# A change to a kernel

A Trainium2 kernel in raw Bass. Each change is traced through the code before it is run; then its result is given, and at the end why.

## The inputs

From the reference program:

~~~python
D_MODEL = 2048
BATCH = 1
SEQ = 256
DEPTH = 1
DEC_BATCH = 8
DEC_SEQ = 1
PAST_LEN = 2048
PAGE_SIZE = 128
A_GROUPS = 8
A_GROUP_DIM = D_MODEL // 16
A_WIDTH = A_GROUPS * A_GROUP_DIM
CHUNK = 128
B_HEADS = 8
B_HEAD_K = 128
B_HEAD_V = D_MODEL // 16
B_KW = B_HEADS * B_HEAD_K
B_VW = B_HEADS * B_HEAD_V
HGRN_CHUNK = 64
N_EXPERTS = 16
N_EXPERT_GROUPS = 4
EXPERTS_PER_GROUP = N_EXPERTS // N_EXPERT_GROUPS
TOP_K = 2
D_FF = D_MODEL // 2
ALPHA = (2.0 * DEPTH) ** 0.25
BETA = (8.0 * DEPTH) ** -0.25
LN_EPS = 1e-5
IN_COLS = 2 * A_WIDTH + 2 * B_KW + 2 * B_VW + 2 * D_MODEL
kernel_name = "hybrid_sgu_hgrn2_grouped_moe_deepnorm_step"
_drawn_inputs = setup_inputs
def setup_inputs(seed: int = 0) -> dict:
    key = jax.random.key(seed)
    ks = jax.random.split(key, 24)
    f32 = jnp.float32
    def nrm(k, shape, scale):
        return scale * jax.random.normal(k, shape, f32)
    return {
        "x_prompt": nrm(ks[0], (BATCH, SEQ, D_MODEL), 1.0),
        "x_sample": nrm(ks[1], (DEC_BATCH, DEC_SEQ, D_MODEL), 1.0),
        "state_hgrn": nrm(ks[2], (DEPTH, DEC_BATCH, B_HEADS, B_HEAD_K, B_HEAD_V), 0.5),
        "w_in": nrm(ks[3], (DEPTH, D_MODEL, IN_COLS), D_MODEL ** -0.5),
        "sgu_ln_g": 1.0 + nrm(ks[4], (DEPTH, A_WIDTH), 0.02),
        "sgu_ln_b": nrm(ks[5], (DEPTH, A_WIDTH), 0.02),
        "w_s": nrm(ks[6], (DEPTH, A_GROUPS, CHUNK, CHUNK), CHUNK ** -0.5),
        "b_s": 1.0 + nrm(ks[7], (DEPTH, A_GROUPS, CHUNK), 0.1),
        "lb_logits": nrm(ks[8], (DEPTH, B_KW), 0.5),
        "hgrn_norm_g": 1.0 + nrm(ks[9], (DEPTH, B_VW), 0.02),
        "w_out_a": nrm(ks[10], (DEPTH, A_WIDTH, D_MODEL), BETA * A_WIDTH ** -0.5),
        "w_out_b": nrm(ks[11], (DEPTH, B_VW, D_MODEL), BETA * B_VW ** -0.5),
        "w_o": nrm(ks[12], (DEPTH, D_MODEL, D_MODEL), BETA * D_MODEL ** -0.5),
        "ln1_g": 1.0 + nrm(ks[13], (DEPTH, D_MODEL), 0.02),
        "ln1_b": nrm(ks[14], (DEPTH, D_MODEL), 0.02),
        "router_w": nrm(ks[15], (D_MODEL, N_EXPERTS), D_MODEL ** -0.5),
        "router_b": nrm(ks[16], (N_EXPERTS,), 0.01),
        "w_gate": nrm(ks[17], (DEPTH, N_EXPERTS, D_MODEL, D_FF), D_MODEL ** -0.5),
        "w_up": nrm(ks[18], (DEPTH, N_EXPERTS, D_MODEL, D_FF), D_MODEL ** -0.5),
        "w_down": nrm(ks[19], (DEPTH, N_EXPERTS, D_FF, D_MODEL), BETA * D_FF ** -0.5),
        "ln2_g": 1.0 + nrm(ks[20], (DEPTH, D_MODEL), 0.02),
        "ln2_b": nrm(ks[21], (DEPTH, D_MODEL), 0.02),
    }
def setup_inputs(seed=0):
    import zlib
    import numpy as np
    out = dict(_drawn_inputs(seed))
    spreads = {}
    factors = {'sgu_ln_g': 22.142,
     'sgu_ln_b': 21.312,
     'hgrn_norm_g': 23.339,
     'ln2_g': 23.55,
     'ln2_b': 22.71,
     'router_b': 2.805,
     'b_s': 4.107}
    for name, (base, spread) in spreads.items():
        noise = np.random.default_rng([zlib.crc32(name.encode()), seed]).standard_normal(out[name].shape)
        drawn = base * np.exp(spread * noise) if base else spread * noise
        out[name] = __import__('jax').numpy.asarray(drawn.astype(out[name].dtype))
    for name, factor in factors.items():
        out[name] = (out[name] * factor).astype(out[name].dtype)
    return out
~~~

## The kernel

This version passes the check below. Parts that the changes do not touch are left out, as marked.

~~~python
from contextlib import ExitStack
import numpy as np
import concourse.bass as bass
from concourse import mybir
F32 = mybir.dt.float32
F32R = mybir.dt.float32r
I32 = mybir.dt.int32
ALU = mybir.AluOpType
ACT = mybir.ActivationFunctionType
AX = mybir.AxisListType
P = 128
D = 2048
NP_ = 256
NS = 8
T = NP_ + NS
KD = D // P
H = 8
# ... lines 18 to 33 left out
N_IN = 80
N_OUT = 32
Q_OUT = N_OUT // 2
QUANTA = N_IN + Q_OUT + KD
QW = KD * P
UNITS = 24
W_FREE = 0
# ... lines 41 to 46 stand in the diff
CHUNKS = len(CUTS) - 1
KEEP_WARM = 20
FIRST = 3
BLK = 32
NEAR = 6
def start_of(name):
# ... lines 53 to 61 left out
def build(nc, x_t, w_in, ws_t, w00, b_s, lng, lnb, lbl, normg, state, woa, wob, wo, ln1g, ln1b, rw, rb,
          wg, wu, wd, ln2g, ln2b, y, st_p, st_s, v_s):
    with ExitStack() as ctx:
        def sem(name):
            return ctx.enter_context(nc.semaphore(name))
# ... lines 67 to 97 left out
        def hi_of(q):
            if FIRST <= q < FIRST + 2:
                return w_early[q - FIRST][:, :]
            return w_hi[q % 3 if q < N_IN + Q_OUT else q % 2]
        raw_early = reg_uv[:, 2 * HT:2 * HT + QW]
        lo_early = parts("lo_early", [P, QW], uv_b + 4 * 2 * HT)
        first_raw = low_words[:, 0:FIRST * QW].rearrange("p (k n) -> p k n", k=KD)
        lo_first = parts("lo_first", [P, FIRST * QW], low_b)[:, :].rearrange("p (k n) -> p k n", k=KD)
        def raw_of(q):
            return raw_early if q == FIRST + 1 else raw_w[q % 4]
        def lo_of(q):
            return lo_early[:, :] if q == FIRST + 1 else w_lo[q % 4][:, :]
        def chunk(buf, c):
# ... lines 111 to 118 stand in the diff
        x_hi = parts("x_hi", [P, KD, T], xt_b)
        y_parts = parts("y_parts", [P, 2, 2, H, T], high_b)
        m_hi = parts("m_hi", [P, KD, T], pk_b)
        m_lo = parts("m_lo", [P, KD, T], qg_b)
        def fm(region, at, tiles):
            return region[:, at:at + tiles * T].rearrange("p (k t) -> p k t", t=T)
        vi = fm(reg_uv, 0, H)
        z = reg_uv[:, HT:HT + H * NP_].rearrange("p (k t) -> p k t", t=NP_)
# ... lines 127 to 131 left out
        qf = fm(reg_qg, 0, H)
        gf = fm(reg_qg, HT, H)
        raw_x = fm(reg_uv, 0, KD)
        up = high[:, :, :].rearrange("p a b -> p (a b)")
        scum = up[:, 0:2048].rearrange("p (k t) -> p k t", t=NP_)
        sc = up[:, 2048:4096].rearrange("p (h a t) -> p h a t", a=2, t=P)
        scx = up[:, 4096:5120].rearrange("p (h t) -> p h t", t=P)
        itm = up[:, 5120:8192].rearrange("p (a c) -> p a c", c=W)
        vtm = up[:, 8192:11264].rearrange("p (a c) -> p a c", c=W)
        wsm = up[:, 11264:12288].rearrange("p (g t) -> p g t", t=P)
        mask = up[:, 12288:13312].rearrange("p (l t) -> p l t", t=P)
        near_mask = up[:, 13056:13056 + NEAR * BLK].rearrange("p (l t) -> p l t", t=BLK)
        near = up[:, 4096:4096 + 2 * H * BLK].rearrange("p (h a t) -> p h a t", a=2, t=BLK)
# ... lines 145 to 150 stand in the diff
        v_dram = nc.dram_tensor("sample_v", [H, NS, P], F32, kind="Internal").ap()
        x1 = reg_uv[:, 3 * HT - 3 * D:3 * HT].rearrange("p (a c) -> p a c", c=D)
        gain_rows = reg_uv[:, 0:P]
        gain_fm = reg_uv[:, P:P + 2 * KD].rearrange("p (a k) -> p a k", a=2)
        def natural(tt, rows, c):
            return x1[rows, tt, 512 * c:512 * c + 512].rearrange("t (w p) -> t p w", w=4)
# ... lines 157 to 178 left out
        ident, _ = place("ident", [P, P])
        ones, _ = place("ones", [P, P])
        before = reg_qg[:, 2 * D:2 * D + P]
# ... lines 182 to 184 left out
        def take(n):
            a = at[0]
            at[0] += n
            return small[:, a:a + n]
        eps = take(1)
        lbw = take(4 * H).rearrange("p (a h) -> p a h", h=H)
        omlb = take(H)
        ngain = take(H)
        w00b = take(H)
        stat = take(90).rearrange("p (a n s) -> p a n s", a=3, s=6)
        mv = take(3 * 4).rearrange("p (a s) -> p a s", s=4)
        nm = take(3)
        spare = take(3)
        iota_far = take(CAP)
        iota_i = take(CAP).bitcast(I32)
        order = take(EG * EG).rearrange("p (e f) -> p e f", f=EG)
        ecol = take(E)
        b64 = take(4)
        valid = take(3)
        fqk = take(3 * H * NS).rearrange("p (a h b) -> p a h b", a=3, b=NS)
# ... lines 205 to 215 stand in the diff
        def rtake(n):
            a = rat[0]
            rat[0] += n
            return rt[:, a:a + n]
        def t3(n=E):
            return rtake(3 * n).rearrange("p (a e) -> p a e", a=3)
        rw_fm, rwb = (up[:, 15360 + KD * E * a:15360 + KD * E * (a + 1)].rearrange("p (k e) -> p k e", e=E) for a in range(2))
        ln1_fm = up[:, 15360 + 2 * KD * E:15360 + 2 * KD * E + 2 * KD].rearrange("p (a k) -> p a k", a=2)
        rwg = pick[:, 0:2, :, :].rearrange("p a b s -> p (a b s)").rearrange("p (k e) -> p k e", e=E)
        wsum, bsum, rbw = (low_end[:, E * a:E * (a + 1)] for a in range(3))
        lg_fm = rtake(T)
# ... lines 227 to 250 left out
        psum = [ctx.enter_context(nc.psum_tensor(f"bank{b}", [P, 512], F32)) for b in range(8)]
        x_in = [sem(f"x_in{q}") for q in range(CHUNKS - 1)]; side_in = sem("side_in"); par_in = sem("par_in"); ws_ready = sem("ws_ready"); ln1_in = sem("ln1_in"); router_in = sem("router_in")
        landed = [sem(f"landed{s}") for s in range(8)]
        w_used = sem("w_used"); once_in = {7: sem("once_in7"), 9: sem("once_in9")}
        x_in.append(once_in[7])
        first_in = [sem(f"first_in{c}") for c in range(CHUNKS - 1)] + [once_in[9]]; first_hi = sem("first_hi"); first_lo = sem("first_lo")
        raw_in = [sem(f"raw_in{s}") for s in range(4)]; hi_ready = sem("hi_ready"); lo_ready = sem("lo_ready")
        xh_ready = sem("xh_ready"); xl_ready = sem("xl_ready"); yh_ready = sem("yh_ready"); yl_ready = sem("yl_ready")
        m_sum = sem("m_sum"); mh_ready = sem("mh_ready"); ml_ready = sem("ml_ready"); x_again_in = sem("x_again_in")
        consts = sem("consts"); warm = sem("warm"); pool_chain = sem("pool_chain")
        gemm = sem("gemm"); act_evac = sem("act_evac"); dve_evac = sem("dve_evac")
        lb_exp = sem("lb_exp"); lb_sub = sem("lb_sub")
        f_ready = sem("f_ready"); logf = sem("logf"); k_ready = sem("k_ready")
        i_tr = sem("i_tr"); i_ev = sem("i_ev"); v_tr = sem("v_tr"); v_ev = sem("v_ev")
# ... lines 265 to 271 stand in the diff
        upper_free = sem("upper_free"); outs = sem("outs"); vs_out = sem("vs_out")
        h_tr = sem("h_tr"); h_ev = sem("h_ev"); l_var = sem("l_var"); l_std = sem("l_std"); l_shift = sem("l_shift"); x1_ready = sem("x1_ready"); res_mm = sem("res_mm"); res_ev = sem("res_ev")
        rw_ready = sem("rw_ready"); sums_mm = sem("sums_mm"); sums_ready = sem("sums_ready"); raw_mm = sem("raw_mm"); raw_ev = sem("raw_ev"); lg_mm = sem("lg_mm"); r_max = sem("r_max"); r_exp = sem("r_exp")
        sel_ready = sem("sel_ready"); rank_mm = sem("rank_mm"); count_mm = sem("count_mm"); plan_ready = sem("plan_ready")
        picked = sem("picked"); g_mm = sem("g_mm"); g_ev = sem("g_ev")
# ... lines 277 to 283 stand in the diff
        LEVEL_AT = [I0 + 4, V0 + 1, V0 + 5, V0 + 10, V0 + 15, V0 + 18, V0 + 21, V0 + 24]
        KFIN_AT, STATE_AT = GA0 + 2, GA0 + 4
        SAMPLE_AT = STATE_AT + 1
        PROD_AT = SAMPLE_AT + 2
        OUT_AT = PROD_AT + 2
        assert PROD_AT + H <= GB0
        SGU_AT = OUT_AT + H - 1
# ... lines 291 to 295 left out
        def _(sp):
            for c in range(CHUNKS):
                col = TILE_COL[0] * P
                sp.dma_start(first_raw[:, CUTS[c]:CUTS[c + 1], :], w_in[P * CUTS[c]:P * CUTS[c + 1], col:col + FIRST * P].rearrange("(k p) n -> p k n", p=P)).then_inc(first_in[c], 16)
# ... lines 300 to 303 left out
            def first_unit(m):
                sp.dma_start(ring_slot(first_slot(m)), weights((0, 1), m)).then_inc(landed[first_slot(m)], 16)
            def once_unit(m):
                sp.dma_start(once[m], weights((0, 1), m)).then_inc(once_in[m], 16)
            for q in range(FIRST, QUANTA):
                if q >= FIRST + 2:
                    sp.wait_ge(gemm, max(FIRST, tiles_done(q - 4)))
                if q < N_IN:
                    col = TILE_COL[q] * P
                    src, kk = w_in[:, col:col + P], KD
                elif q < N_IN + Q_OUT:
                    j = (q - N_IN) // 2
                    src, kk = (woa, wob)[(q - N_IN) % 2][:, 2 * P * j:2 * P * (j + 1)], H
# ... lines 317 to 328 stand in the diff
                if j >= 4 and j % 2 == 0 and j <= 12:
                    sp.wait_ge(gemm, N_IN + N_OUT)
                    first_unit(j // 2 - 2)
            for m in (5, 6, 8):
                sp.wait_ge(gemm, N_IN + N_OUT + KD - {5: 2, 6: 1, 8: 0}[m])
                first_unit(m)
            sp.wait_ge(raw_mm, 1)
            once_unit(7)
            once_unit(9)
            def expert_pair(i, experts, first=False, last=False):
                for m in range(ONCE if first else 0, UNITS):
# ... lines 340 to 343 left out
                    sp.wait_ge(w_used, i * UNITS + (W_FREE + m - back + 1))
                    if last and m >= UNITS - 4:
                        q = m % 4
                        src = wd[experts[1], :, 512 * q:512 * q + 512].rearrange("(k p) n -> p k n", p=P)
                        if m < UNITS - 1:
                            sp.dma_start(by_block(ring_slot(s)), src).then_inc(landed[s], 16)
                        else:
                            sp.dma_start(by_block(ring_slot(s))[:, 0:4, :], src[:, 0:4, :]).then_inc(landed[s], 16)
                            sp.dma_start(by_block(ring_slot(s))[:, 4:8, :], src[:, 4:8, :]).then_inc(half_in, 16)
                    else:
                        sp.dma_start(ring_slot(s), weights(experts, m)).then_inc(landed[s], 16)
# ... lines 355 to 358 left out
            sp.wait_ge(plan_ready, 1)
            pairs = sp.value_load(plan[0:1, 0:1], min_val=0, max_val=NOVP)
            with sp.If(pairs > 0):
                sp.wait_ge(gain_ev, 4)
                sp.wait_ge(xg_ready, 7)
# ... lines 364 to 367 left out
            sp.wait_ge(w_used, pairs * UNITS + ((NPAIR - 1) * UNITS + W_FREE + 19))
            for a, par in enumerate((ln2g, ln2b)):
                for nn in range(4):
                    sp.dma_start(ln2q[32 * nn:32 * nn + 32, a, :], par[512 * nn:512 * nn + 512].partition_broadcast(32)).then_inc(ln2q_in, 16)
            def store(tt, c, made):
                sp.wait_ge(ya_ready if tt else y_ready, made)
                sp.dma_start(y[P * tt:P * tt + P, 512 * c:512 * c + 512], acc[:, tt, 512 * c:512 * c + 512]).then_inc(y_out, 16)
# ... lines 375 to 382 left out
            sp.wait_ge(ys_ready, 1)
            for nn in range(2):
                sp.dma_start(y[2 * P:2 * P + NS, 512 * nn:512 * nn + 512], acc_s[32 * nn:32 * nn + NS, :]).then_inc(y_out, 16)
            sp.wait_ge(y_out, 16 * 12)
        @block.gpsimd
        def _(pool):
            n = [0]
            def link(ins):
                n[0] += 1
                ins.then_inc(pool_chain, 1)
                pool.wait_ge(pool_chain, n[0])
# ... lines 394 to 412 left out
            pool.nop().then_inc(consts, 1)
            pool.wait_ge(xl_ready, CHUNKS)
# ... lines 415 to 427 left out
            pool.nop().then_inc(ws_ready, 1)
# ... lines 429 to 431 left out
            with nc.allow_non_contiguous_dma("sample rows"):
                pool.dma_start(v_dram.rearrange("h b v -> b h v"), itm[0:NS, 2, :].rearrange("b (h v) -> b h v", v=P)).then_inc(v_out, 16)
# ... lines 434 to 439 left out
            def load_state(h):
                pool.dma_start(s0b[h % 4], state[:, h].rearrange("b k v -> k b v")).then_inc(s0_in[h % 4], 16)
            for h in range(H):
# ... lines 443 to 450 left out
                pool.wait_ge(s_new, h + 1)
                if h + 2 < H:
                    load_v(h + 2)
                pool.wait_ge(s_q, h + 1)
                pool.dma_start(st_s[:, h].rearrange("b k v -> k b v"), s0b[a]).then_inc(s_out[a], 16)
                if h == 4:
                    pool.wait_ge(v_ln, 3)
                    pool.dma_start(v_s, vtm[0:NS, 2, :]).then_inc(vs_out, 16)
                if 1 <= h and h + 3 < H:
                    pool.wait_ge(s_out[(h - 1) % 4], 16)
# ... lines 461 to 482 left out
            pool.nop().then_inc(quarter_ready, 1)
            pool.wait_ge(hid_ready, 2 * NPAIR - 1)
            for c in range(4):
                for a, par in enumerate((ln2g, ln2b)):
                    pool.dma_start(ln2_rows[32 * c + a:32 * c + a + 1, :], par[512 * c:512 * c + 512].unsqueeze(0)).then_inc(rows_in, 16)
            pool.wait_ge(outs, 16)
            pool.wait_ge(vs_out, 16)
            for a in range(4):
                pool.wait_ge(s_out[a], 16 * 2)
        @block.tensor
        def _(pe):
            def gemm_tile(n, hi, lo, of_hi, of_lo):
                if n >= 4:
                    p = n - 4
                    if p < N_IN:
                        pe.wait_ge(act_evac, p + 1)
                    else:
# ... lines 500 to 507 stand in the diff
                    pe.matmul(out, hi[k], of_hi[:, k, :], start=(k == 0), stop=False)
                    pe.matmul(out, hi[k], of_lo[:, k, :], start=False, stop=False)
                    mm = pe.matmul(out, lo[k], of_hi[:, k, :], start=False, stop=(k == kk - 1))
                mm.then_inc(gemm, 1)
            def transposes(done, src, batch, evacuated):
                if batch:
                    pe.wait_ge(evacuated, 3)
                for tt in range(2):
                    for j in range(4):
                        mm = pe.transpose(psum[4 + tt][:, P * j:P * (j + 1)], src[:, 4 * batch + j, P * tt:P * tt + P], ident[:, :])
                    mm.then_inc(done, 1)
                for j in range(4):
                    mm = pe.matmul(psum[6][32 * j:32 * j + NS, 0:P], src[:, 4 * batch + j, 2 * P:2 * P + NS], ident[:, :], start=True, stop=True)
                mm.then_inc(done, 1)
            def level(lv):
# ... lines 523 to 552 left out
                for h in range(H):
                    for tt in range(2):
                        for j in range(P // BLK):
                            rows, at_t = slice(BLK * j, BLK * j + BLK), P * tt + BLK * j
                            at_col = BLK * (2 * h + tt)
# ... lines 558 to 569 left out
            def side(n):
# ... lines 571 to 600 left out
                if SAMPLE_AT <= n < SAMPLE_AT + H:
                    h = n - SAMPLE_AT
                    b = psum[4]
                    if h:
                        pe.wait_ge(o_ev, h)
# ... lines 606 to 614 left out
                if n == SGU_AT + 1:
                    pe.wait_ge(v_ln, 3)
                    pe.wait_ge(o_ev, 9)
# ... lines 618 to 620 left out
                if SGU_AT <= n < SGU_AT + 4:
                    for g in (2 * (n - SGU_AT), 2 * (n - SGU_AT) + 1):
# ... lines 623 to 625 left out
                        else:
                            pe.wait_ge(o_ev, 8)
                            pe.wait_ge(s_qe, 8)
# ... lines 629 to 634 left out
                if NORM_AT <= n < NORM_AT + 2:
                    for h in range(4 * (n - NORM_AT), 4 * (n - NORM_AT) + 4):
                        b = psum[4 + h % 4]
                        if h >= 4:
                            pe.wait_ge(n_std, h - 3)
                        else:
                            pe.wait_ge(sgu_ev, 9)
                            pe.wait_ge(o_sq, 1)
                        pe.matmul(b[:, 0:T], ones[:, :], osq[:, h, :], start=True, stop=True).then_inc(n_mm, 1)
            def sample_products(h):
# ... lines 645 to 664 stand in the diff
                pe.matmul(psum[7][:, 0:P], ones[:, :], ones[:, :], start=True, stop=True)
            for c in range(CHUNKS):
                for n in range(FIRST):
                    out = psum[n][:, 0:T]
                    hi, lo = hi_of(n).rearrange("p (k n) -> p k n", k=KD), lo_first[:, :, P * n:P * n + P]
                    if n == 0:
                        pe.wait_ge(xl_ready, c + 1)
                    pe.wait_ge(first_lo, FIRST * c + n + 1)
# ... lines 673 to 676 left out
                    if c == CHUNKS - 1:
# ... lines 678 to 726 left out
            pe.wait_ge(half_stats, 1)
# ... lines 728 to 831 left out
            def scatter_first(i, done):
                if done == 1:
# ... lines 834 to 836 left out
                    for nn in range(4):
# ... lines 838 to 840 left out
                        if nn >= 2:
                            mm.then_inc(early_mm, 1)
                elif 2 <= done < 6:
                    tt, two = divmod(done - 2, 2)
                    pe.wait_ge(early_ev, 2 * (done - 2) + 1)
                    for half in range(2):
                        rows = slice(64 * half, 64 * half + 64)
                        pe.matmul(psum[6 + half][:, :], (pick_t, pick_swap)[half][rows, P * tt:P * tt + P], ob[rows, 512 * two:512 * two + 512], start=True, stop=True).then_inc(early_mm, 1)
# ... lines 849 to 872 left out
            def down_last(i):
                pe.wait_ge(rows_in, 16 * 8)
                pe.wait_ge(pick_ev, i + 1)
                pe.wait_ge(early_ev, 9)
                gain_out().then_inc(gain_mm, 1)
# ... lines 878 to 885 left out
                for c in range(4):
                    if c >= 2:
                        pe.wait_ge(lob_act, c - 1)
                        pe.wait_ge(lob_dve, c - 1)
                    wt = by_block(unit(i, 20 + c))
                    for k in range(8):
                        if c == 3 and k == 4:
                            pe.wait_ge(half_in, 32)
# ... lines 894 to 905 left out
            def scatter_last(i, c):
                if c < 3:
                    pe.wait_ge(lob_act, c + 1)
                    pe.wait_ge(lob_dve, c + 1)
# ... lines 910 to 912 left out
                if c == 0:
                    pe.wait_ge(gain_ev, 4)
# ... lines 915 to 959 left out
            def sample_average(n):
                pe.wait_ge(s_part, n + 1)
                pe.matmul(psum[0][:, n:n + 1], quarter, mv[:, 2, n:n + 1], start=True, stop=True).then_inc(s_avg, 1)
            def norm_bank(tt, c):
                return psum[(0, 1, 2, 4)[c] if tt == 0 else (3, 6, 7, 5)[c]]
            def carried(c, ready):
                pe.wait_ge(xg_ready, ready)
                pe.matmul(norm_bank(1, c)[:, :], ident[:, :], scaled_acc[:, 1, 512 * c:512 * c + 512], start=True, stop=False)
            def shifted(tt, c):
                rows = slice(32 * c, 32 * c + 2)
                pe.matmul(norm_bank(tt, c)[:, :], shift_rows[rows, P * tt:P * tt + P], ln2_rows[rows, :], start=(tt == 0), stop=True).then_inc(rank_two, 1)
            def last_norm(made):
# ... lines 972 to 976 left out
                pe.wait_ge(shift_ready, 1)
# ... lines 978 to 981 left out
                mm.then_inc(shift_mm, 1)
                fill(2)
                pe.wait_ge(shift_ev, 1)
# ... lines 985 to 992 left out
                pe.wait_ge(quarter_ready, 1)
                pe.wait_ge(y_ready, 1)
# ... lines 995 to 1003 left out
            with pe.Else():
# ... lines 1005 to 1008 left out
                gain_out().then_inc(gain_mm, 1)
                last_norm(7)
        @block.scalar
        def _(act):
# ... lines 1013 to 1018 left out
            def hi_part(q):
                if q < QUANTA:
                    if q >= FIRST + 2:
                        ahead = 3 if q < N_IN + Q_OUT + 2 else 2
                        act.wait_ge(gemm, tiles_done(q - ahead))
                    act.wait_ge(raw_in[q % 4], 16 * raw_count(q))
                    act.copy(hi_of(q), raw_of(q)).then_inc(hi_ready, 1)
# ... lines 1026 to 1033 stand in the diff
                act.copy(x_hi[:, part, :], raw_x[:, part, :]).then_inc(xh_ready, 1)
# ... lines 1035 to 1044 stand in the diff
                    act.wait_ge(lvl_mm, 4 * (lv + 1))
                    act.wait_ge(lvl_up, lv)
                else:
                    act.wait_ge(logf, 1)
                    act.wait_ge(zeroed, 1)
                h = 1 << lv
# ... lines 1051 to 1054 left out
            dest = {"q": qf, "i": vi, "v": vi, "u": u, "g": gf, "ga": ga, "gb": gb}
            for n in range(N_IN):
                name, j = evac_of[n]
                act.wait_ge(gemm, n + 1)
                src = psum[n % 4][:, 0:T]
                if name == "f":
                    act.activation(pcum[:, j, :], src, ACT.Sigmoid)
                    act.activation(kf[:, j, :], src, ACT.Sigmoid, scale=-1.0).then_inc(act_evac, 1)
                else:
# ... lines 1064 to 1071 left out
                    if name == "gb" and j == 0:
                        act.wait_ge(s_new, 8)
                        act.wait_ge(s_out[0], 32)
                        act.wait_ge(s_out[1], 32)
                    act.activation(dest[name][:, j, :], src, func[name]).then_inc(act_evac, 1)
                if PROD_AT < n <= PROD_AT + H:
                    h = n - PROD_AT - 1
# ... lines 1079 to 1085 stand in the diff
                    act.wait_ge(consts, 1)
                    act.wait_ge(lb_sub, 1)
                    act.activation(lbw[:, 1, :], lbw[:, 1, :], ACT.Exp).then_inc(lb_exp, 1)
                if name == "q" and j == 3:
                    act.wait_ge(f_ready, 1)
                    act.activation(pcum[:, :, 0:NP_], pcum[:, :, 0:NP_], ACT.Ln).then_inc(logf, 1)
# ... lines 1092 to 1104 left out
                if n == SGU_AT + 2:
                    act.wait_ge(o_ev, 9)
                    act.activation(osq[:, :, :], qf[:, :, :], ACT.Square).then_inc(o_sq, 1)
                if NORM_AT <= n < NORM_AT + 2:
                    for h in range(4 * (n - NORM_AT), 4 * (n - NORM_AT) + 4):
                        act.wait_ge(n_mm, h + 1)
                        act.activation(ostd[:, h, :], psum[4 + h % 4][:, 0:T], ACT.Sqrt, bias=eps, scale=1.0 / P).then_inc(n_std, 1)
                if n == Y_AT:
                    act.wait_ge(upper_free, 1)
                    for br, src in ((0, u), (1, qf)):
                        act.copy(y_parts[:, br, 0, :, :], src).then_inc(yh_ready, 1)
            for r in range(Q_OUT):
                if r + 3 < Q_OUT + 2:
                    hi_part(N_IN + r + 3)
                if r % 2 == 1:
                    act.wait_ge(m_sum, r // 2 + 1)
                    act.copy(m_hi[:, r - 1:r + 1, :], gb[:, r - 1:r + 1, :]).then_inc(mh_ready, 1)
# ... lines 1122 to 1125 left out
            act.copy(lg_fm, psum[7][:, 0:T]).then_inc(raw_ev, 1)
# ... lines 1127 to 1141 left out
            def pair(i, last=False):
                for a in range(2):
# ... lines 1144 to 1149 left out
                    act.copy(hidt.rearrange("p j f s -> p (j f s)"), psum[2 * a][:, :]).then_inc(hid_ev, 1)
                    if a == 0:
# ... lines 1152 to 1154 left out
                        act.copy(pick_t, psum[7][:, 0:2 * P + 32]).then_inc(pick_ev, 1)
                    if last and a:
                        act.wait_ge(gain_mm, 1)
                        for c in range(4):
                            act.copy(ln2_gain[:, 512 * c:512 * c + 512], psum[c if c < 2 else 4 + c][:, :]).then_inc(gain_ev, 1)
                        act.activation(spare[:, 2:3], eps, ACT.Sqrt)
                        for c in range(4):
                            act.wait_ge(w_used, i * UNITS + (W_FREE + 20 + c + 1))
                            act.copy(ob[0:64, 256 * c:256 * c + 256], psum[4 + c % 2][0:64, 0:256]).then_inc(lob_act if c < 3 else ob_act, 1)
                    else:
                        act.wait_ge(w_used, i * UNITS + (W_FREE + (13, 24)[a]))
                        if last:
                            act.copy(ob[:, 0:512], psum[4][:, :]).then_inc(ob_act, 1)
                        else:
                            act.copy(ob[64 * a:64 * a + 64, 0:512], psum[4][0:64, :])
                            act.copy(ob[64 * a:64 * a + 64, 512:1024], psum[4][64:128, :]).then_inc(ob_act, 1)
# ... lines 1171 to 1175 left out
            with act.If(pairs > 0):
                with act.Fori(0, pairs) as j:
                    pair(j + NPAIR)
                act.wait_ge(gain_mm, 2)
                for c in range(4):
                    act.copy(ln2_gain[:, 512 * c:512 * c + 512], psum[c if c < 2 else 4 + c][:, :]).then_inc(gain_ev, 1)
                act.wait_ge(again, 3)
            act.wait_ge(l_var, 3)
            act.activation(mv[:, 0:2, 2], mv[:, 0:2, 1], ACT.Sqrt, bias=eps).then_inc(l_std, 1)
            act.wait_ge(shift_mm, 1)
            act.copy(shift_rows[0:98, :], psum[0][0:98, 0:2 * P]).then_inc(shift_ev, 1)
            def scaled(c, made):
                act.wait_ge(rank_two, made)
                act.activation(acc[:, 1, 512 * c:512 * c + 512], psum[(3, 6, 7, 5)[c]][:, :], ACT.Identity, scale=mv[:, 1, 3:4]).then_inc(ya_ready, 1)
# ... lines 1190 to 1195 left out
            act.wait_ge(ys_ready, 1)
            for nn in range(2, 4):
                act.dma_start(y[2 * P:2 * P + NS, 512 * nn:512 * nn + 512], acc_s[32 * nn:32 * nn + NS, :]).then_inc(y_out, 16)
        @block.vector
        def _(dve):
            chain = [0]
            def link(ins):
                chain[0] += 1
                ins.then_inc(dve_chain, 1)
                dve.wait_ge(dve_chain, chain[0])
            def lo_to(q_end):
                while lo_next[0] <= min(q_end, QUANTA - 1):
                    q = lo_next[0]
# ... lines 1209 to 1215 stand in the diff
                part = slice(CUTS[c], CUTS[c + 1])
                dve.wait_ge(xh_ready, c + 1)
                dve.tensor_tensor(x_lo[:, part, :], raw_x[:, part, :], x_hi[:, part, :].bitcast(F32), ALU.subtract).then_inc(xl_ready, 1)
# ... lines 1219 to 1228 stand in the diff
            dve.tensor_tensor(lbw[:, 1, :], lbw[:, 0, :], lbw[:, 0, :], ALU.subtract).then_inc(lb_sub, 1)
            dve.wait_ge(lb_exp, 1)
# ... lines 1231 to 1239 stand in the diff
            link(dve.tensor_tensor(lbw[:, 3, :], lbw[:, 2, :], lbw[:, 2, :], ALU.subtract))
            link(dve.tensor_scalar(omlb, lbw[:, 3, :], -1.0, 1.0, ALU.mult, ALU.add))
            for h in range(H):
                lo_to(h + 2)
                dve.wait_ge(act_evac, h + 1)
# ... lines 1245 to 1247 left out
            link(dve.tensor_copy(fqk[:, 0, :, :], pcum[:, :, NP_:T]))
            dve.tensor_copy(fqk[:, 2, :, :], kf[:, :, NP_:T]).then_inc(f_ready, 1)
            lo_to(17)
            dve.wait_ge(act_evac, 16)
            dve.tensor_copy(fqk[:, 1, :, :], qf[:, :, NP_:T]).then_inc(k_ready, 1)
            def evac_tm(tr, ev, dst, batch):
                for tt in range(2):
                    dve.wait_ge(tr, 3 * batch + tt + 1)
                    dve.tensor_copy(dst[:, tt, 512 * batch:512 * batch + 512], psum[4 + tt][:, :]).then_inc(ev, 1)
                dve.wait_ge(tr, 3 * batch + 3)
                for j in range(4):
                    at_col = 512 * batch + P * j
# ... lines 1260 to 1322 left out
            for tt in range(3):
# ... lines 1324 to 1330 left out
                link(dve.tensor_scalar(row, row, mv[0:m, tt, 0:1], mv[0:m, tt, 3:4], ALU.subtract, ALU.mult))
# ... lines 1332 to 1335 left out
            lo_to(KFIN_AT + 1)
            dve.wait_ge(lvl_exp, 17)
            dve.tensor_tensor(z, z, kf[:, :, 0:NP_], ALU.mult).then_inc(kf_ev, 1)
            lo_to(KFIN_AT + 2)
            dve.wait_ge(kf_tr, 4)
            for r in range(4):
                dve.tensor_copy(ktm[:, r // 2, 512 * (r % 2):512 * (r % 2) + 512], psum[4 + r][:, :]).then_inc(kf_ev, 1)
            lo_to(STATE_AT + 2)
            dve.wait_ge(st_mm, 1)
# ... lines 1345 to 1350 stand in the diff
                link(dve.tensor_tensor(s0b[a], s0b[a], fqk[:, 0, h, :].unsqueeze(2).broadcast_to([P, NS, P]), ALU.mult))
# ... lines 1352 to 1365 stand in the diff
                lo_to(SGU_AT + g // 2 + 2)
                dve.wait_ge(sgu_mm, g + 1)
                link(dve.tensor_tensor(b, b, bsb[:, g:g + 1, :].broadcast_to([P, 2, P]), ALU.add))
                ug = u[:, g, 0:NP_].rearrange("p (a t) -> p a t", t=P)
                dve.tensor_tensor(ug, ug, b, ALU.mult).then_inc(sgu_ev, 1)
            dve.wait_ge(vs_tr, 1)
            vs = psum[6][:, 0:H * NS].rearrange("p (g b) -> p g b", b=NS)
            link(dve.tensor_tensor(vs, vs, w00b.unsqueeze(2).broadcast_to([P, H, NS]), ALU.mult))
            link(dve.tensor_tensor(vs, vs, bsb[:, :, 0:1].broadcast_to([P, H, NS]), ALU.add))
            dve.tensor_tensor(u[:, :, NP_:T], u[:, :, NP_:T], vs, ALU.mult).then_inc(sgu_ev, 1)
            lo_to(NORM_AT + 1)
            dve.wait_ge(o_sq, 1)
            for h in range(H):
                ins = dve.scalar_tensor_tensor(out=qf[:, h, :], in0=qf[:, h, :], scalar=ngain[:, h:h + 1], in1=gf[:, h, :],
# ... lines 1380 to 1391 left out
            dve.wait_ge(s_out[2], 32)
            dve.wait_ge(s_out[3], 32)
            dve.nop().then_inc(upper_free, 1)
            for br, src in ((0, u), (1, qf)):
                lo_to(Y_AT + 2 + br)
                dve.wait_ge(yh_ready, br + 1)
                dve.tensor_tensor(y_parts[:, br, 1, :, :], src, y_parts[:, br, 0, :, :].bitcast(F32), ALU.subtract).then_inc(yl_ready, 1)
            def merged_lo(r):
                dve.wait_ge(mh_ready, r + 1)
                two = slice(2 * r, 2 * r + 2)
                dve.tensor_tensor(m_lo[:, two, :], gb[:, two, :], m_hi[:, two, :].bitcast(F32), ALU.subtract).then_inc(ml_ready, 1)
            lo_to(N_IN + 2)
            dve.wait_ge(act_evac, N_IN)
            for r in range(Q_OUT):
# ... lines 1406 to 1417 left out
                for f in range(2):
# ... lines 1419 to 1424 left out
                    else:
                        dve.tensor_tensor(gb[:, j, :], gb[:, j, :], psum[n % 4][:, 0:T], ALU.mult).then_inc(dve_evac, 1)
# ... lines 1427 to 1451 left out
            for j in range(KD):
# ... lines 1453 to 1463 left out
                if j == KD - 2:
                    dve.memset(sel_at, -1.0)
                    last_stats(0).then_inc(half_stats, 1)
# ... lines 1467 to 1486 left out
            dve.tensor_tensor(logit, logit, r1[:, :, 0:1].broadcast_to([P, 3, E]), ALU.subtract).then_inc(r_max, 1)
# ... lines 1488 to 1558 left out
            def out_part(i, c):
                dve.wait_ge(w_used, i * UNITS + (W_FREE + 20 + c + 1))
                dve.tensor_copy(ob[64:128, 256 * c:256 * c + 256], psum[4 + c % 2][64:128, 0:256]).then_inc(lob_dve if c < 3 else ob_dve, 1)
# ... lines 1562 to 1564 left out
            def add_first(i):
                dve.wait_ge(early_mm, 2)
# ... lines 1567 to 1569 left out
                ins.then_inc(early_ev, 1)
                for tt in range(2):
                    for nn in range(4):
                        part = acc[:, tt, 512 * nn:512 * nn + 512]
                        dve.wait_ge(early_mm, 2 + 4 * tt + nn + 1)
                        dve.tensor_tensor(part, part, psum[6 + nn % 2][:, :], ALU.add).then_inc(early_ev, 1)
            def add_part(i, c):
                for half in range(2):
                    at_col = 512 * c + 256 * half
# ... lines 1579 to 1584 left out
            def gain_part(tt, c):
                cols = slice(512 * c, 512 * c + 512)
                dve.tensor_tensor(scaled_acc[:, tt, cols], acc[:, tt, cols], ln2_gain[:, cols], ALU.mult).then_inc(xg_ready, 1)
# ... lines 1588 to 1624 left out
            def pair(i, last=False, own=False):
# ... lines 1626 to 1640 left out
                if last:
                    dve.wait_ge(early_ev, N_SC)
                    dve.memset(stat[:, 0, 4, 1:2], 1.0)
                    out_part(i, 0)
                    for c in range(4):
                        add_part(i, c)
                        ins = stats_part(i, 0, c)
                        if c < 3:
                            dve.wait_ge(gain_ev, 4)
# ... lines 1650 to 1697 left out
            def scaled(c, made):
                cols = slice(512 * c, 512 * c + 512)
                dve.wait_ge(rank_two, made)
                dve.scalar_tensor_tensor(out=acc[:, 0, cols], in0=scaled_acc[:, 0, cols], scalar=mv[:, 0, 3:4], in1=psum[(0, 1, 2, 4)[c]][:, :],
                                         op0=ALU.mult, op1=ALU.add).then_inc(y_ready, 1)
            def last_norm(own):
                dve.wait_ge(l_std, 2)
                link(dve.reciprocal(mv[:, 0:2, 3], mv[:, 0:2, 2]))
                dve.scalar_tensor_tensor(out=stat[:, 0, 4, 0:1], in0=mv[:, 0, 0:1], scalar=-1.0, in1=mv[:, 0, 3:4], op0=ALU.mult, op1=ALU.mult).then_inc(shift_ready, 1)
# ... lines 1707 to 1712 left out
                dve.bn_aggr(ms[:, 0:2], stat[:, 2, 0, :]).then_inc(s_part, 1)
                gain_part(0, 3)
                dve.wait_ge(xg_ready, 8 if own else 15)
                scaled(0, 1)
                scaled(1, 6)
                dve.wait_ge(s_part, 1)
                dve.wait_ge(s_avg, 1)
                link(dve.tensor_tensor(ms[:, 2:3], ms[:, 0:1], psum[0][:, 0:1], ALU.subtract))
                link(dve.tensor_tensor(ms[:, 2:3], ms[:, 2:3], ms[:, 2:3], ALU.mult))
                dve.tensor_tensor(ms[:, 1:2], ms[:, 1:2], ms[:, 2:3], ALU.add).then_inc(s_part, 1)
                scaled(2, 7)
                scaled(3, 4)
                dve.wait_ge(s_avg, 2)
# ... lines 1726 to 1729 left out
                dve.wait_ge(ln2q_in, 16 * 8)
                link(dve.scalar_tensor_tensor(out=acc_s, in0=acc_s, scalar=ms[:, 0:1], in1=ln2q[:, 0, :], op0=ALU.subtract, op1=ALU.mult))
                dve.scalar_tensor_tensor(out=acc_s, in0=acc_s, scalar=ms[:, 3:4], in1=ln2q[:, 1, :], op0=ALU.mult, op1=ALU.add).then_inc(ys_ready, 1)
# ... lines 1733 to 1788 left out
~~~

## The check

Each version is built for the chip and then run in the instruction-level simulator with its race detector on. The run must end, and the outputs must be finite and agree with the reference within bounds. A version can fail by a data race, a semaphore race, a deadlock, NaN or inf, wrong values, a read of memory that it has not written, or a refusal by the build. The simulator fills memory that was never written with NaN and refuses most reads of bytes that still belong to an earlier tile.

## Change 1, to the kernel above

~~~diff
--- before.py
+++ after.py
@@ -41,6 +41,7 @@
 ONCE = 10
 UNIT_ORDER = [(0, p, q) for p in (0, 1) for q in range(4)] + [(1, 0, 0)] + [(0, 2, q) for q in range(4)] + [(1, p, q) for p in range(3) for q in range(4) if (p, q) != (0, 0)]
 LEVELS = 8
+LAG = 4
 N_SC = 9
 WARM_UP = 15
 CUTS = (0, 2, 4, 6, 8, 10, 13, 16)
@@ -111,8 +112,6 @@
             return buf.rearrange("p (k n) -> p k n", k=KD)[:, CUTS[c]:CUTS[c + 1], :]
         def chunk_of(buf, q, c):
             return buf[:, CUTS[c]:CUTS[c + 1], P * q:P * q + P]
-        def by_rows(buf):
-            return buf.rearrange("p (k n) -> p k n", k=KD)
         def raw_count(q):
             return q // 4 + (1 if q % 4 >= FIRST else 0)
         x_lo = parts("x_lo", [P, KD, T], low_b + 4 * 3 * SLOT)
@@ -145,6 +144,7 @@
         lngb = reg_uv[:, 2 * HT:2 * HT + 2 * W].rearrange("p (a c) -> p a c", c=W)
         bsb = up[:, 15360:16384].rearrange("p (g t) -> p g t", t=P)
         ktm = reg_uv[:, HT:HT + 2 * W].rearrange("p (a c) -> p a c", c=W)
+        apart = up[:, 12288:12288 + 2 * NS * 32].rearrange("p (a n) -> p a n", a=2)
         s0b = [buf[:, 1024 * a:1024 * (a + 1)].rearrange("p (b v) -> p b v", v=P)
                for buf in (reg_uv[:, HT:HT + 2048], up[:, 0:2048]) for a in range(2)]
         vb = [reg_uv[:, 1024 * a:1024 * (a + 1)].rearrange("p (b v) -> p b v", v=P) for a in range(2)]
@@ -205,11 +205,10 @@
         wt_at = fqk.rearrange("p a h b -> p (a h b)")[:, 0:3 * NITEM].rearrange("p (a i) -> p a i", i=NITEM)
         sel_at = take(3 * NITEM).rearrange("p (a i) -> p a i", i=NITEM)
         plan = take(1 + NOV).bitcast(I32)
-        own = take(2 * NS).rearrange("p (c b) -> p c b", b=NS)
         group_sum = take(E)
         assert at[0] <= 648, at
         pick, _ = place("pick", [P, 3, 2, CAP])
-        outer = pick[:, 0:2, :, :].rearrange("p a b s -> p (a b s)")
+        outer = pick[:, 0, :, :].rearrange("p b s -> p (b s)")
         assert where[0] <= 229368, where
         rt = reg_pk
         rat = [KD * P]
@@ -265,7 +264,7 @@
         lvl_exp = sem("lvl_exp"); lvl_z = sem("lvl_z"); lvl_mm = sem("lvl_mm"); lvl_cp = sem("lvl_cp"); lvl_up = sem("lvl_up")
         kf_tr = sem("kf_tr"); kf_ev = sem("kf_ev"); st_mm = sem("st_mm"); st_ev = sem("st_ev")
         v_out = sem("v_out"); vb_in = [sem(f"vb_in{a}") for a in range(2)]; s0_in = [sem(f"s0_in{a}") for a in range(4)]
-        half_stats = sem("half_stats"); s_new = sem("s_new"); s_q = sem("s_q"); s_qe = sem("s_qe"); s_o = sem("s_o"); s_out = [sem(f"s_out{a}") for a in range(4)]
+        half_stats = sem("half_stats"); s_new = sem("s_new"); s_q = sem("s_q"); s_qe = sem("s_qe"); s_o = sem("s_o"); s_oe = sem("s_oe"); s_out = [sem(f"s_out{a}") for a in range(4)]
         o_mm = sem("o_mm"); o_ev = sem("o_ev"); vs_tr = sem("vs_tr"); sgu_mm = sem("sgu_mm"); sgu_ev = sem("sgu_ev")
         v_ln = sem("v_ln"); v_ln_var = sem("v_ln_var"); v_std = sem("v_std")
         o_sq = sem("o_sq"); n_mm = sem("n_mm"); n_std = sem("n_std")
@@ -277,7 +276,7 @@
         silu = sem("silu"); hid_ready = sem("hid_ready"); hid_tr = sem("hid_tr"); hid_ev = sem("hid_ev")
         ob_act = sem("ob_act"); ob_dve = sem("ob_dve"); weighted = sem("weighted"); pick_tr = sem("pick_tr"); pick_ev = sem("pick_ev")
         sc_mm = sem("sc_mm"); sc_ev = sem("sc_ev")
-        early_mm = sem("early_mm"); early_ev = sem("early_ev"); half_in = x_in[0]; half_raw = sem("half_raw"); rows_in = sem("rows_in"); gain_mm = sem("gain_mm"); gain_ev = sem("gain_ev"); xg_ready = sem("xg_ready"); shift_ready = sem("shift_ready"); shift_mm = sem("shift_mm"); shift_ev = sem("shift_ev"); rank_two = sem("rank_two"); ya_ready = sem("ya_ready"); ln2q_in = sem("ln2q_in"); quarter_ready = sem("quarter_ready"); s_part = sem("s_part"); s_avg = sem("s_avg"); lob_act = sem("lob_act"); lob_dve = sem("lob_dve"); again = sem("again"); y_ready = sem("y_ready"); ys_ready = sem("ys_ready"); y_out = sem("y_out")
+        early_mm = sem("early_mm"); early_ev = sem("early_ev"); half_in = x_in[0]; rows_in = sem("rows_in"); gain_mm = sem("gain_mm"); gain_ev = sem("gain_ev"); xg_ready = sem("xg_ready"); shift_ready = sem("shift_ready"); shift_mm = sem("shift_mm"); shift_ev = sem("shift_ev"); rank_two = sem("rank_two"); ya_ready = sem("ya_ready"); ln2q_in = sem("ln2q_in"); quarter_ready = sem("quarter_ready"); s_part = sem("s_part"); s_avg = sem("s_avg"); lob_act = sem("lob_act"); lob_dve = sem("lob_dve"); again = sem("again"); y_ready = sem("y_ready"); ys_ready = sem("ys_ready"); y_out = sem("y_out")
         zeroed = sem("zeroed"); dve_chain = sem("dve_chain")
         I0, V0, U0, GA0, GB0 = (start_of(s) for s in ("i", "v", "u", "ga", "gb"))
         DIAG_AT, I_TR_AT, V_TR_AT = I0 + 1, (I0 + 5, V0), (V0 + 4, V0 + 8)
@@ -317,12 +316,8 @@
                 else:
                     j = q - N_IN - Q_OUT
                     src, kk = wo[:, P * j:P * (j + 1)], KD
-                dst, src = raw_of(q).rearrange("p (k n) -> p k n", k=kk), src.rearrange("(k p) n -> p k n", p=P)
-                if q == FIRST:
-                    sp.dma_start(dst[:, 0:KD // 2, :], src[:, 0:KD // 2, :]).then_inc(half_raw, 16)
-                    sp.dma_start(dst[:, KD // 2:KD, :], src[:, KD // 2:KD, :]).then_inc(raw_in[q % 4], 16)
-                else:
-                    sp.dma_start(dst, src).then_inc(raw_in[q % 4], 16)
+                sp.dma_start(raw_of(q).rearrange("p (k n) -> p k n", k=kk),
+                             src.rearrange("(k p) n -> p k n", p=P)).then_inc(raw_in[q % 4], 16)
                 if q == N_IN + 8:
                     sp.dma_start(xt[:, :, :], x_t.rearrange("(k p) t -> p k t", p=P)).then_inc(x_again_in, 16)
                 j = q - N_IN - Q_OUT
@@ -500,8 +495,6 @@
                         pe.wait_ge(dve_evac, p - N_IN + 1)
                 kk = len(hi)
                 for k in range(kk):
-                    if n == FIRST and k == KD // 2:
-                        pe.wait_ge(lo_ready, 1)
                     if n == N_IN + N_OUT and k % 2 == 0:
                         pe.wait_ge(ml_ready, k // 2 + 1)
                     out = psum[n % 4][:, 0:T]
@@ -645,20 +638,18 @@
                 pe.wait_ge(s_new, h + 1)
                 if h >= 2:
                     pe.wait_ge(s_qe, h - 1)
-                q_of = fqk.rearrange("p a h b -> p (a h b)")[:, NS * (H + h):NS * (H + h) + 32]
-                for j in range(4):
-                    mm = pe.matmul(psum[5 + 2 * (h % 2)][32 * j:32 * j + 32, 0:2 * P], q_of, s0b[h % 4][:, 2 * j:2 * j + 2, :], start=True, stop=True)
+                for c in range(2):
+                    for j in range(4):
+                        b = 2 * j + c
+                        mm = pe.matmul(psum[5 + 2 * (h % 2)][32 * j:32 * j + 32, 0:P], apart[:, h % 2, 32 * b:32 * b + 32], s0b[h % 4][:, b, :], start=(c == 0), stop=(c == 1))
                 mm.then_inc(s_q, 1)
             def sample_out(h):
                 pe.wait_ge(s_qe, h + 1)
-                for c in range(2):
-                    mm = pe.matmul(psum[6][:, NS * h:NS * h + NS], outer[:, P * c:P * c + P], own[:, c, :], start=(c == 0), stop=(c == 1))
-                mm.then_inc(s_o, 1)
+                if h >= 3:
+                    pe.wait_ge(s_oe, h - 2)
+                pe.transpose(psum[6][:, P * (h % 3):P * (h % 3) + P], outer, ident[:, :]).then_inc(s_o, 1)
             def split_of(q, kk):
-                if q == FIRST:
-                    pe.wait_ge(first_lo, FIRST * CHUNKS + 1)
-                else:
-                    pe.wait_ge(lo_ready, q + 1 - FIRST)
+                pe.wait_ge(lo_ready, q + 1 - FIRST)
                 return tuple(w.rearrange("p (k n) -> p k n", k=kk) for w in (hi_of(q), lo_of(q)))
             pe.wait_ge(warm, 1)
             for _ in range(WARM_UP):
@@ -1026,8 +1017,6 @@
             for c in range(CHUNKS):
                 part = slice(CUTS[c], CUTS[c + 1])
                 act.dma_start(raw_x[:, part, :], x_t[P * CUTS[c]:P * CUTS[c + 1], :].rearrange("(k p) t -> p k t", p=P)).then_inc(x_in[c], 16)
-            act.wait_ge(warm, 1)
-            act.copy(spare[:, 0:1], ones[:, 0:1])
             for c in range(CHUNKS):
                 part = slice(CUTS[c], CUTS[c + 1])
                 act.wait_ge(x_in[c], 16)
@@ -1035,10 +1024,7 @@
                 act.wait_ge(first_in[c], 16)
                 for q in range(FIRST):
                     act.copy(chunk(hi_of(q), c), chunk_of(first_raw, q, c)).then_inc(first_hi, 1)
-            act.wait_ge(half_raw, 16)
-            act.copy(by_rows(hi_of(FIRST))[:, 0:KD // 2, :], by_rows(raw_of(FIRST))[:, 0:KD // 2, :]).then_inc(first_hi, 1)
-            act.wait_ge(raw_in[FIRST % 4], 16 * raw_count(FIRST))
-            act.copy(by_rows(hi_of(FIRST))[:, KD // 2:KD, :], by_rows(raw_of(FIRST))[:, KD // 2:KD, :]).then_inc(hi_ready, 1)
+            hi_part(FIRST)
             hi_part(FIRST + 1)
             def exps(lv):
                 if lv:
@@ -1079,7 +1065,7 @@
                     act.wait_ge(s_q, h + 1)
                     if h:
                         act.wait_ge(s_o, h)
-                    act.copy(outer, psum[5 + 2 * (h % 2)][:, 0:2 * P]).then_inc(s_qe, 1)
+                    act.copy(outer, psum[5 + 2 * (h % 2)][:, 0:P]).then_inc(s_qe, 1)
                 if n + 3 >= FIRST + 2:
                     hi_part(n + 3)
                 if n == 1:
@@ -1209,7 +1195,7 @@
                     dve.wait_ge(hi_ready, q + 1 - FIRST)
                     dve.tensor_tensor(lo_of(q), raw_of(q), hi_of(q).bitcast(F32), ALU.subtract).then_inc(lo_ready, 1)
                     lo_next[0] += 1
-            lo_next = [FIRST + 1]
+            lo_next = [FIRST]
             dve.memset(ones[:, :], 1.0).then_inc(warm, 1)
             dve.memset(up[:, 0:4096 + 2 * H * BLK], 0.0).then_inc(zeroed, 1)
             for c in range(CHUNKS):
@@ -1219,10 +1205,6 @@
                 for q in range(FIRST):
                     dve.wait_ge(first_hi, FIRST * c + q + 1)
                     dve.tensor_tensor(chunk_of(lo_first, q, c), chunk_of(first_raw, q, c), chunk(hi_of(q), c).bitcast(F32), ALU.subtract).then_inc(first_lo, 1)
-            dve.wait_ge(first_hi, FIRST * CHUNKS + 1)
-            dve.tensor_tensor(by_rows(lo_of(FIRST))[:, 0:KD // 2, :], by_rows(raw_of(FIRST))[:, 0:KD // 2, :], by_rows(hi_of(FIRST))[:, 0:KD // 2, :].bitcast(F32), ALU.subtract).then_inc(first_lo, 1)
-            dve.wait_ge(hi_ready, 1)
-            dve.tensor_tensor(by_rows(lo_of(FIRST))[:, KD // 2:KD, :], by_rows(raw_of(FIRST))[:, KD // 2:KD, :], by_rows(hi_of(FIRST))[:, KD // 2:KD, :].bitcast(F32), ALU.subtract).then_inc(lo_ready, 1)
             lo_to(4)
             dve.wait_ge(par_in, 16 * 3)
             dve.wait_ge(consts, 1)
@@ -1231,9 +1213,6 @@
             for j in range(P // BLK):
                 rows = slice(BLK * j, BLK * j + BLK)
                 dve.tensor_copy(near_mask[rows, :, :], mask[rows, 0:NEAR, rows])
-            link(dve.memset(own, 0.0))
-            for c in range(2):
-                dve.tensor_copy(own[:, c, c:NS:2], ident[:, c:P:34])
             dve.tensor_reduce(group_sum.unsqueeze(2), ident[:, :].rearrange("p (g e) -> p e g", g=4)[:, 0:E, :], AX.X, ALU.add)
             link(dve.reciprocal(lbw[:, 2, :], lbw[:, 1, :]))
             link(dve.tensor_tensor(lbw[:, 2, :], lbw[:, 1, :], lbw[:, 2, :], ALU.mult))
@@ -1345,6 +1324,12 @@
             for r in range(2):
                 ins = dve.tensor_copy(scum[:, 4 * r:4 * r + 4, 0:P], psum[4 + r][:, :].rearrange("p (h v) -> p h v", v=P))
             ins.then_inc(st_ev, 1)
+            def sample_rows(h):
+                dve.wait_ge(s_o, h + 1)
+                at_col = P * (h % 3)
+                dve.tensor_copy(qf[:, h, NP_:T].rearrange("p (j c) -> p j c", c=2),
+                                psum[6][:, at_col:at_col + 4 * 34].rearrange("p (j x) -> p j x", x=34)[:, :, 0:2]).then_inc(s_oe, 1)
+            link(dve.memset(apart, 0.0))
             for h in range(H):
                 a = h % 4
                 dve.wait_ge(s0_in[a], 16 * (h // 4 + 1))
@@ -1352,14 +1337,22 @@
                 dve.wait_ge(o_mm, h + 1)
                 dve.tensor_copy(qf[:, h, 0:NP_], psum[4][:, 0:NP_]).then_inc(o_ev, 1)
                 lo_to(PROD_AT + h + 1)
+                if h >= 2:
+                    dve.wait_ge(s_q, h - 1)
+                dve.tensor_copy(apart[:, h % 2, 0:33 * NS - 32:33], fqk[:, 1, h, :])
                 dve.wait_ge(vb_in[h % 2], 16 * (h // 2 + 1))
                 for b in range(NS):
                     ins = dve.scalar_tensor_tensor(out=s0b[a][:, b, :], in0=vb[h % 2][:, b, :], scalar=fqk[:, 2, h, b:b + 1], in1=s0b[a][:, b, :],
                                                    op0=ALU.mult, op1=ALU.add)
                 ins.then_inc(s_new, 1)
+                if h >= LAG:
+                    sample_rows(h - LAG)
+            for h in range(H - LAG, H):
+                lo_to(OUT_AT + h + 1)
+                sample_rows(h)
+            dve.wait_ge(s_oe, H)
             lo_to(OUT_AT + H + 1)
-            dve.wait_ge(s_o, 8)
-            dve.tensor_copy(qf[:, :, NP_:T], psum[6][:, 0:H * NS].rearrange("p (h b) -> p h b", b=NS)).then_inc(o_ev, 1)
+            dve.nop().then_inc(o_ev, 1)
             dve.wait_ge(act_evac, U0 + 8)
             for g in range(H):
                 b = psum[(4, 5, 7)[g % 3]][:, 0:NP_].rearrange("p (a t) -> p a t", t=P)
~~~

### Trace

1. The hunks in order.
- `LAG = 4` is added and `by_rows` removed.
- `apart` is added over `up[:, 12288:12800]`.
- `own` is removed. `outer` shrinks to `pick[:, 0, :, :]`.
- Semaphore `s_oe` is added and `half_raw` removed.
- SP: tile q=3 is loaded by one DMA on `raw_in[3]`.
- PE: the `lo_ready` wait in the middle of tile 3 goes. `sample_products` accumulates into banks 5/7. `sample_out` transposes into three 128-column slots of bank 6. `split_of` loses its special case.
- ACT: the `warm` wait and the copy to `spare` go. `hi_part(FIRST)` replaces the halves. `outer` is copied from 128 columns.
- DVE: `lo_next` starts at 3. The halves and the filling of `own` go. `sample_rows`, the memset of `apart` and the copy into it are added. The final read of bank 6 becomes a nop.

2. Does tile 3 still get its parts? `raw_count(3)` = 0 + 1, so `hi_part(3)` waits `raw_in[3]` ≥ 16, which the single DMA gives. Since 3 < FIRST + 2, no gemm wait is issued. ACT raises `hi_ready` to 1. `lo_to(4)` starts at q=3, waits `hi_ready` ≥ 1, writes `w_lo[3]` and raises `lo_ready` to 1. PE waits `lo_ready` ≥ 3+1-3 = 1. Tile 4 follows with 2 and 2. `first_lo` now ends at 21, and the printed first-tile waits go no higher than FIRST*c+n+1 = 21. The path closes.

3. What went with `act.wait_ge(warm, 1)`? It guarded the ACT read of `ones` in the removed copy. PE keeps its own wait on `warm`, and the printed ACT work on levels waits `zeroed`. The printed lines read `spare` only as column 2. Semaphore count: one removed, one added.

4. Is `apart` indexed correctly? It is [P, 2, 256]. The copy targets `0:33*NS-32:33` = 0:232:33, that is 0, 33, 66, 99, 132, 165, 198, 231: eight columns for the eight batches. In block 32b..32b+31 the only nonzero column is b. Product b = 2j + c writes partitions 32j..32j+31, where only row b is nonzero. The rows filled are 32j+2j+c = 34j+c. For j=0: 0, 1; for j=3: 102, 103. Starting with c=0 and accumulating c=1 happens within one quadrant per j, and the next start there comes only with head h+2, after `s_qe` ≥ h+1. All 128 rows are written before ACT copies them.

5. Are the bytes of `apart` free and written? The region is the first four levels of `mask`. The printed reader of `mask` is the DVE copy to `near_mask` (13056 up, not overlapped). The remaining level code is left out, and the memset stands after the state read in DVE order. The memset is linked, so the copy into `apart` follows its completion. PE reads after `s_new` ≥ h+1, raised by a later DVE instruction than the copy. Reuse of slot h%2 waits `s_q` ≥ h-1: for h=2, `s_q` ≥ 1, so product 0 is done. `y_parts`, 8448 words from the base of `high`, stays below 12288. Nothing printed collides.

6. Is the transposed result read correctly? `outer` is [128, 128], since CAP is 64 (four CAP made 256 before). Transposed, column 34j+c holds batch 2j+c. `sample_rows` reads at_col..at_col+136 split by 34, the first two of each: offsets 0, 1, 34, 35, 68, 69, 102, 103. The largest slice ends at 256+136 = 392, inside the 512 columns. Destination `(j c)` gives batch 2j+c. Values are right.

7. Can the new waits form a cycle? The calls of `sample_out` are left out; `OUT_AT` = `PROD_AT`+2 suggests head h at tile PROD_AT+h+2. It waits `s_oe` ≥ h-2, given by `sample_rows(h-3)` in DVE trip h+1. That trip needs `o_mm` h+2 (tile PROD_AT+h-1), `s_q` ≥ h, and `lo_to(PROD_AT+h+2)`, fed by ACT at tile PROD_AT+h-1, which waits only `s_o` ≥ h-2. First case h=3: row 0 in trip 4. Last, h=7: row 4 is the first of the tail after the loop, needing `s_o` ≥ 5. Every dependence points to an earlier head. The final nop follows `s_oe` ≥ 8, so `o_ev` still reaches 9.

8. Who touches bank 6, and when? The old code wrote columns `NS*h` and read the bank once, after `s_o` ≥ 8. Now PE transposes head h into columns 128*(h%3) after `pe.wait_ge(s_oe, h - 2)`, while DVE reads head k after `dve.wait_ge(s_o, k + 1)`. Is PE's write for head 7 ordered with DVE's read of head 5 or 6? Head 7 needs `s_oe` ≥ 5, which covers rows 0 to 4. Row 5 needs `s_o` ≥ 6, row 6 needs `s_o` ≥ 7; neither needs 8. The bytes differ (slot 1 against slots 2 and 0), but the bank and all four quadrants are the same.

9. Does another wait order them? PE's head 7 also waits `s_qe` ≥ 8, raised by ACT after `s_q` ≥ 8 and `s_o` ≥ 7; the tail of DVE needs nothing beyond `s_o` and `lo_to`. In the middle, DVE trip 6 runs `sample_rows(2)` just after raising `s_new` to 7, while PE's head 4 needs `s_oe` ≥ 2, rows 0 and 1, so it may run beside row 2. Three slots with a lag were chosen so that these overlap.

10. What does sharing mean? The Trainium skill on PSUM says a TensorE write and a VectorE read in one bank and quadrant at once raise `PSUM_COLLISION`, even at disjoint columns, and that the guard must be by bank and quadrant. Elsewhere the printed code separates by bank: products use 5 and 7, and `psum[4][:, 0:NP_]` holds one head under an `o_ev` wait although two would fit. The three slots break that.

11. Weighing: values, waits, aliasing and progress all hold. The remaining fault is bank 6, where PE's writes and DVE's reads of neighbouring heads have no order between them. Whether the check counts different columns of one bank as a conflict is the open point. The forecast is a race by PSUM bank, with passing a real possibility if only bytes are compared.

Verdict before the run: it fails with a data race (chance of passing: 42 in 100).

### Result

The version failed with a data race.

~~~text
PsumBankConflict: PSUM bank conflict (core 0): PE WRITE(bank6) and the earlier DVE READ(bank6) both use PSUM bank 6, partitions 0-31, and nothing orders them: the earlier instruction is DVE instruction #276 and engine PE is only synchronized with DVE instructions through #265.
Prior Instruction I-10469 : DVE TensorCopy wait:S[s_o]>=1 out=[dt.float32@reg_qg_55_set+256:[[4224, 128], [1, 8]]] in=[dt.float32@bank6_set:[[512, 128], [34, 4], [1, 2]]]  update:S[s_oe]++1
Current Instruction I-4546 :  PE Matmult wait:S[s_qe]>=2 out=[dt.float32@bank6_set+128:[[512, 128], [1, 128]]] in=[dt.float32@ident_72_set:[[128, 128], [1, 128]], dt.float32@pick_75_set:[[384, 128], [1, 128]]] start_tensor_calc=True stop_tensor_calc=True is_transpose=True tile_size=(128, 128) tile_position=(0, 0)  update:S[s_o]++1
~~~

## Trying a fix

Steps 8 to 10 found this. The prior instruction is `sample_rows(0)` reading bank 6 after `s_o` 1; the current one is head 1's transpose at column 128, waiting `s_qe` 2. DVE #276 lies beyond #265. Each transpose must wait for all previous heads' reads.

~~~diff
--- before.py
+++ after.py
@@ -646,6 +646,6 @@
             def sample_out(h):
                 pe.wait_ge(s_qe, h + 1)
-                if h >= 3:
-                    pe.wait_ge(s_oe, h - 2)
+                if h:
+                    pe.wait_ge(s_oe, h)
                 pe.transpose(psum[6][:, P * (h % 3):P * (h % 3) + P], outer, ident[:, :]).then_inc(s_o, 1)
             def split_of(q, kk):
~~~

Head h now writes bank 6 only after rows 0 to h-1, and row h still waits `s_o` h+1, so writes and reads alternate. The risk is a cycle: row h-1 runs in DVE trip h+3, which likely needs `o_mm` h+4 from tile PROD_AT+h+1, one tile before the likely call. The tail adds no later need. A fault hidden behind the first report, for instance around `apart`, remains possible. Chance of passing: 77 in 100.

The patched version passed the check.

The run confirms the patch and that no wait in it closes a cycle; the patched version was not run on a chip. It cures the fault and gives up the overlap of PE's write with DVE's reads of older heads. One slot would now do for three. "Each transpose must wait for all previous heads' reads" is too strong: the three slots in three banks would satisfy the rule with the old `s_oe` wait, and so would writing several heads before any of them is read, as before the change. No printed line shows a further bank to be free. The calls of `sample_out` and the instruction that raises `o_mm` are left out, so the tiles named in the try were a guess.

## Why change 1 failed

The rule is that a PSUM bank and quadrant is guarded as a whole, not by address; the message applies it and the Trainium skill's PSUM page states it. Before the change, bank 6 was protected by one DVE read after `dve.wait_ge(s_o, 8)`.

A chip could give wrong results: by that page, colliding reads mostly return wrong data (not run).

The trace in hindsight. Steps 8 and 10 decided it. The reported pair is earlier than the traced ones: `if h >= 3` gives head 1 no `s_oe` wait at all.
False: step 3, "read `spare` only as column 2"; `act.activation(spare[:, 2:3], eps, ACT.Sqrt)` writes it.
False: step 7, "Every dependence points to an earlier head"; trip h+1 needs `o_mm` h+2, a later head at an earlier tile.
Step 9 looked past `lo_ready`: DVE's `lo_to` calls stand between the tail rows, so row 5 against head 7 hangs on the left-out placement of `sample_out`. Step 7 also rested on that placement. Its "waits only `s_o` ≥ h-2" leaves out the printed `act.wait_ge(s_q, h + 1)` and `act.wait_ge(gemm, n + 1)` of that ACT tile.
The doubt in step 11 is settled: different columns of one bank do count. Its progress claim also holds under the stricter wait of the patched version, which ran to its end.

To carry over. When a change splits one PSUM bank into slots that PE fills while DVE empties others, check that every write is ordered with every read of that bank and quadrant, including those of the first heads, which a guard such as `if h >= 3` exempts. The same holds for any two of PE, ACT and DVE, and for reads against reads.
